# A change to a kernel

A Trainium2 kernel in raw Bass. Each change is traced through the code before it is run; then its result is given, and at the end why.

## The inputs

From the reference program:

~~~python
D_MODEL = 1024
BATCH = 1
SEQ = 512
DEPTH = 1
MIX_WIDTH = D_MODEL
ATT_WIDTH = MIX_WIDTH // 2
RWKV_WIDTH = MIX_WIDTH - ATT_WIDTH
HD_ATT = 64
H_ATT = ATT_WIDTH // HD_ATT
HD_RWKV = 64
H_RWKV = RWKV_WIDTH // HD_RWKV
Q_LORA = 256
KV_LATENT = 128
IDX_HEADS = 8
IDX_DIM = 64
TOPK_MAX = 256
Q_BLOCK = 128
NUM_BUCKETS = 32
MAX_DISTANCE = 128
DECAY_LORA = 64
AAA_LORA = 64
GATE_LORA = 160
GN_EPS = 64e-5
ATT_COLS = Q_LORA + KV_LATENT + IDX_DIM + IDX_HEADS
RWKV_COLS = 3 * RWKV_WIDTH + DECAY_LORA + AAA_LORA + GATE_LORA
IN_COLS = ATT_COLS + RWKV_COLS
D_FF = -(-8 * D_MODEL // 768) * 256
NORM_EPS = 1e-6
DEPTH_2 = 2
CHUNK = 64
RMS_EPS = 1e-6
D_FF_2 = 2816
POOL_WINDOWS = (2, 4, 8, 16)
POOL_GROUP = D_MODEL // 8
POOL_WIDTH = POOL_GROUP * len(POOL_WINDOWS)
FOX_HEADS = 8
FOX_HEAD_DIM = D_MODEL // (2 * FOX_HEADS)
FOX_WIDTH = FOX_HEADS * FOX_HEAD_DIM
AB_IN = POOL_WIDTH + 3 * FOX_WIDTH + FOX_HEADS
AB_MIX = POOL_WIDTH + FOX_WIDTH
MLA_HEADS = 16
MLA_V = 64
def setup_inputs(seed=0):
    out = dict(first_inputs(seed))
    for name, value in second_inputs(seed + 1).items():
        if name != "x":
            out[name + "_2"] = value
    return out
def setup_inputs(seed=0):
    import zlib
    import numpy as np
    out = dict(_drawn_inputs(seed))
    spreads = {}
    factors = {'mix_post_norm': 2.98,
     'ffn_post_norm': 3.696,
     'q_norm': 4.289,
     'kv_norm': 4.446,
     'idx_k_norm': 4.831,
     'w_decay_up': 8.0,
     'a0': 3.581,
     'k_k': 8.0,
     'k_a': 3.007,
     'ln_x_gain': 4.314,
     'ln_x_bias': 8.0,
     'mla_q_norm_2': 8.0,
     'mla_kv_norm_2': 8.0}
    for name, (base, spread) in spreads.items():
        noise = np.random.default_rng([zlib.crc32(name.encode()), seed]).standard_normal(out[name].shape)
        drawn = base * np.exp(spread * noise) if base else spread * noise
        out[name] = __import__('jax').numpy.asarray(drawn.astype(out[name].dtype))
    for name, factor in factors.items():
        out[name] = (out[name] * factor).astype(out[name].dtype)
    return out
~~~

## The kernel

This version passes the check below. Parts that the changes do not touch are left out, as marked.

~~~python
import math
from collections import namedtuple
from contextlib import ExitStack
import numpy as np
import concourse.bass as bass
from concourse import mybir
F32 = mybir.dt.float32
F32R = mybir.dt.float32r
I32 = mybir.dt.int32
ALU = mybir.AluOpType
ACT = mybir.ActivationFunctionType
AX = mybir.AxisListType
P = 128
# ... lines 14 to 34 left out
for _name, _n in (("ident", P), ("ones", P), ("heads", P), ("eps", 4), ("freq", 2), ("flip", P), ("eye", C), ("first", C), ("first_t", C)) + tuple(
# ... lines 36 to 39 left out
ROWS_A = (("ada_b", 48), ("mix_pre_norm", 8), ("c", 8), ("mix_post_norm", 8), ("ffn_pre_norm", 8), ("ffn_post_norm", 8),
          ("q_norm", 2), ("kv_norm", 1), ("w0", 4), ("a0", 4), ("k_k", 4), ("k_a", 4), ("r_k", 4),
          ("ln_x_gain", 4), ("ln_x_bias", 4))
ROWS_B = (("norm_ffn_2", 32), ("norm_mix_2", 16), ("norm_final_2", 8), ("mla_q_norm_2", 2), ("mla_kv_norm_2", 1),
# ... lines 44 to 54 left out
FIRST_ROWS = 3
N_A, N_B, N_1 = (sum(n for _, n in rows) for rows in (ROWS_A, ROWS_B, ROWS_A[:FIRST_ROWS]))
# ... lines 57 to 66 left out
    def add(self, name, count, src, marks=2, split=True, frees=None, halves=False):
# ... lines 68 to 76 left out
        self.slots, self.before, self.parts, self.count, self.half = [], [], [], [], []
# ... lines 78 to 110 left out
class Core:
    def __init__(self, nc, ctx, io, plan):
# ... lines 113 to 116 left out
        self.par = sb("par", [P, PAR_W])
# ... lines 118 to 126 left out
        self.banks = ctx.enter_context(nc.psum_tensor("bank", [P, 8, 512], F32))
        self.bank = [self.banks[:, i, :] for i in range(8)]
# ... lines 129 to 136 left out
    def k(self, name):
        a, b = CONST[name]
        return self.const[:, a:b]
    def p(self, name, i=0):
        return self.par[:, COL[name] + i:COL[name] + i + 1]
    def keep_clock(self, pe, bank, n):
        for _ in range(n):
            pe.matmul(bank[:, 0:P], self.k("ident"), self.k("ident"), start=True, stop=True)
# ... lines 145 to 171 left out
        self.K, self.src, self.dst, self.bank = K, src, dst, bank
# ... lines 173 to 185 left out
        K, d = self.K, self.dst
# ... lines 187 to 194 left out
        K = self.K
        K.nc.scalar.activation(K.warm[:, :], K.k("eps")[:, 0:1], ACT.Sqrt)
class Rstd:
    def __init__(self, K, st, tag, bank, out, width, sums=None):
        self.K, self.bank, self.out, self.width, self.sums = K, bank, out, width, sums
# ... lines 200 to 203 left out
        K = self.K
# ... lines 205 to 211 left out
    def spread(self, pe):
        K = self.K
        pe.wait_ge(self.s_inv, 1)
        for b in range(TB):
            last = pe.matmul(K.bank[self.out][:, b * P:(b + 1) * P], self.col[:, b:b + 1].broadcast_to([P, P]), K.k("ident"),
# ... lines 217 to 222 left out
    def __init__(self, K, st, gain, exact=False):
        self.K, self.gain, self.exact = K, gain, exact
        self.s_sq, self.s_hh, self.s_lo, self.s_acc = st.sems("next_squared", "next_high", "next_low", "next_squares_added")
    def scalar(self, k):
        K = self.K
# ... lines 228 to 232 left out
        K = self.K
# ... lines 234 to 238 left out
        K = self.K
# ... lines 240 to 246 left out
class PostNorm:
    def __init__(self, K, st, coef, acc, sq):
        self.K, self.coef, self.acc, self.sq, self.col = K, coef, acc, sq, st.sb("post_col", [P, TB])
# ... lines 250 to 252 left out
        K = self.K
# ... lines 254 to 257 left out
    def sums(self, pe, prev):
        K = self.K
# ... lines 260 to 271 left out
        for b in range(TB):
            last = pe.matmul(K.bank[5][:, b * P:(b + 1) * P], self.col[:, b:b + 1].broadcast_to([P, P]), K.k("ident"), start=True, stop=True)
        last.then_inc(self.s_spread, 1)
    def root(self, act):
        K = self.K
# ... lines 277 to 282 left out
        K = self.K
# ... lines 284 to 288 left out
        K = self.K
# ... lines 290 to 292 left out
        self.K, self.coef = K, coef
# ... lines 294 to 297 left out
        K, act = self.K, self.K.nc.scalar
# ... lines 299 to 307 left out
        K = self.K
# ... lines 309 to 314 left out
        K, c = self.K, self.coef(KD - 1)
# ... lines 316 to 330 left out
        K, last, ones = self.K, (KD - 1) % 2, self.K.k("ones")
# ... lines 332 to 348 left out
        K = self.K
# ... lines 350 to 354 left out
class MixNorm:
    def __init__(self, K, st, coef, gain, shift):
        self.K, self.coef, self.gain, self.shift = K, coef, gain, shift
        self.s_u, self.s_root, self.s_inv, self.s_post, self.s_norm, self.s_h = st.sems(
            "new_squares", "root", "inverse", "post_spread", "norm_spread", "normed")
    def spread(self, pe):
        K = self.K
        for col, bank, s, first in ((K.post_inv, 5, self.s_post, None), (K.next_inv, 7, self.s_norm, self.s_inv)):
            if first:
                pe.wait_ge(first, 1)
            for b in range(TB):
                last = pe.matmul(K.bank[bank][:, b * P:(b + 1) * P], col[:, b:b + 1].broadcast_to([P, P]), K.k("ident"), start=True, stop=True)
            last.then_inc(s, 1)
    def new_squares(self, dve):
        K, v = self.K, self.K.nc.vector
# ... lines 370 to 380 left out
        K = self.K
        act.wait_ge(self.s_u, 1)
        K.nc.scalar.activation(K.next_inv, K.next_inv, ACT.Sqrt, bias=K.k("eps")[:, 0:1], scale=1.0 / D).then_inc(self.s_root, 1)
# ... lines 384 to 387 left out
        K, v = self.K, self.K.nc.vector
# ... lines 389 to 403 left out
    def __init__(self, K, sec, st, first, defer=None, post=None, source=None, mix=None, given=None):
        self.K, self.nc, self.defer, self.source = K, K.nc, defer, source
# ... lines 406 to 428 left out
        K, s = self.K, self.K.plan.segments[name]
# ... lines 430 to 441 left out
        K, s = self.K, self.K.plan.segments[name]
# ... lines 443 to 455 left out
        K, c = self.K, self.nc.scalar.copy
# ... lines 457 to 471 left out
        K = self.K
# ... lines 473 to 480 left out
        K = self.K
# ... lines 482 to 493 left out
        K, source, c = self.K, self.source, self.nc.scalar.copy
# ... lines 495 to 505 left out
        K, source, v = self.K, self.source, self.nc.vector
# ... lines 507 to 525 left out
        K, s = self.K, self.K.plan.segments[name]
# ... lines 527 to 540 left out
        K = self.K
# ... lines 542 to 556 left out
        K, v = self.K, self.nc.vector
# ... lines 558 to 582 left out
        K = self.K
# ... lines 584 to 586 left out
        K = self.K
# ... lines 588 to 591 left out
        K = self.K
# ... lines 593 to 602 left out
        K = self.K
# ... lines 604 to 612 left out
    def feature(self, pe, k, wait, cols=slice(0, T)):
# ... lines 614 to 643 left out
    rows = list(rows)
# ... lines 645 to 682 left out
    def __init__(self, K, name, hidden=False):
        self.K, self.st, self.parts, self.act = K, stage(K, name), [], None
# ... lines 685 to 742 left out
class Modulation:
    def __init__(self, K, st, name, first, at=0, count=None, rows=(6, 7), turned=5):
        self.K, self.nc, self.name, self.first = K, K.nc, name, first
        self.seg = K.plan.segments[name]
        self.at, self.count, self.rows, self.turned = at, count or self.seg["count"], rows, turned
# ... lines 748 to 751 left out
        K = self.K
# ... lines 753 to 758 left out
        K = self.K
# ... lines 760 to 765 left out
        K = self.K
# ... lines 767 to 784 left out
    def silu(self):
        K = self.K
        self.nc.scalar.activation(K.coef[:, 0:8], K.par[:, COL["c"]:COL["c"] + 8], ACT.Silu).then_inc(self.s_silu, 1)
# ... lines 788 to 790 left out
        K = self.K
        act.wait_ge(K.tiles_done, self.seg["mark0"] + r + 1)
        self.nc.scalar.activation(self.row[:, r % 2, :], K.bank[self.rows[r % 2]][:, 0:WC], ACT.Copy).then_inc(self.s_row, 1)
    def vector(self, dve):
        K, v, mod, coef = self.K, self.nc.vector, self.K.mod, self.K.coef
        par = lambda name: K.par[:, COL[name]:COL[name] + KD]
        dve.wait_ge(self.s_turned, self.count)
        a, b = self.first + 2 * self.at, self.first + 2 * (self.at + self.count)
        v.tensor_tensor(mod[:, a:b], K.bank[self.turned][:, a:b], K.par[:, a:b], ALU.add)
        dve.drain()
        if self.first == 0:
            v.scalar_tensor_tensor(coef[:, 8:16], mod[:, 8:16], 1.0, par("mix_pre_norm"), ALU.add, ALU.mult)
class ModulationSums:
    BANK = 6
    def __init__(self, K, st, R, name, first, at, count):
        self.K, self.R, self.nc, self.first = K, R, K.nc, first
# ... lines 807 to 810 left out
    def clear(self, dve):
        K, R, v = self.K, self.R, self.nc.vector
        n = self.count
        if self.at == 0:
# ... lines 815 to 817 left out
            v.tensor_tensor(R.sel[:, :], K.k("ident")[:, 0:n], K.k("ident")[:, 32:32 + n], ALU.add)
            for g in (2, 3):
                dve.drain()
                v.tensor_tensor(R.sel[:, :], R.sel[:, :], K.k("ident")[:, 32 * g:32 * g + n], ALU.add)
# ... lines 822 to 825 left out
        K, n, last_r = self.K, self.seg["n0"] + self.at + r, self.count - 1
# ... lines 827 to 845 left out
    def vector(self, dve):
        K, n = self.K, self.count
# ... lines 848 to 851 left out
        return self.nc.vector.tensor_tensor(v(K.mod[:, a:a + 2 * n]), turned, v(K.par[:, a:a + 2 * n]), ALU.add)
    def factors(self):
        K, v, mod, coef = self.K, self.nc.vector, self.K.mod, self.K.coef
        par = lambda name: K.par[:, COL[name]:COL[name] + KD]
        v.tensor_tensor(coef[:, 16:24], mod[:, 16:24], par("mix_post_norm"), ALU.mult)
        v.scalar_tensor_tensor(coef[:, 24:32], mod[:, 32:40], 1.0, par("ffn_pre_norm"), ALU.add, ALU.mult)
        v.tensor_tensor(coef[:, 32:40], mod[:, 40:48], par("ffn_post_norm"), ALU.mult)
class FirstPart:
    GROUPS = KD // 2
    def __init__(self, K, sec, follows, M, sq, wuq, room):
        self.K, self.nc, self.M, self.sq = K, K.nc, M, sq
        st = sec.part("first")
        self.seg = K.plan.segments["mod1"]
        self.split = Split(K, sec, st, follows)
        self.hh, self.hl = self.split.hh, self.split.hl
        self.rows, self.root, self.row = st.sb("rows", [P, 2, P]), st.sb("root", [P, TB]), (M.wa, M.g)
        rkv = M.rkv[:, :, :].rearrange("p a b -> p (a b)")
        self.xin = rkv[:, 0:TB * D].rearrange("p (t n) -> p t n", n=D)
        words = 2 * O_R
        flat = (rkv[:, 8 * T:8 * T + words], rkv[:, 8 * T + D:8 * T + D + words], wuq[:, :, :].rearrange("p a b -> p (a b)")[:, 0:words],
                room[:, 0:2, :].rearrange("p a b -> p (a b)")[:, 0:words])
        self.raw, self.iwt = flat, room[:, :, :].rearrange("p a b -> p (a b)")[0:8, 3 * T + KD * 72:4 * T + KD * 72]
        self.wh, self.wl = ([w[:, 1, j * D:j * D + words] for j in range(2)] for w in (sec.wh, sec.wl))
        self.s_x, self.s_w = [st.sem(f"x_in{t}") for t in range(TB)], [st.sem(f"latent_weights_in{j}") for j in range(self.GROUPS)]
        (self.s_ident, self.s_zero, self.s_rows1, self.s_rows2, self.s_turn1, self.s_turn2, self.s_par, self.s_clear, self.s_silu, self.s_root, self.s_inv,
         self.s_spread) = st.sems("ident", "rows_zero", "first_rows", "late_rows", "first_rows_turned", "late_rows_turned", "par", "mod_cleared", "silu_c",
                                  "root", "inverse", "spread")
        (self.s_xt, self.s_xv, self.s_xa, self.s_row, self.s_turned, self.s_h, self.s_hh, self.s_lo, self.s_wh, self.s_wl, self.s_done, self.s_latent,
         self.s_latent_sq) = st.sems("x_turned", "x_vector", "x_scalar", "mod_row", "mod_turned", "feature", "feature_high", "feature_low", "latent_high",
                                     "latent_low", "rows_multiplied", "latents_out", "latents_squared")
        self.first = None
        sec.add(self)
    def rows_in(self, e, which, group, at, sem):
        n = 0
        for name, cnt in group:
            for dst, src in param_rows(self.K.io, name, cnt, self.rows, which, at):
                e.dma_start(dst, src).then_inc(sem, 16)
                n += 1
            at += cnt
        return n
    def weights_in(self, sp, j):
        w_in = self.K.io["w_in"][0].rearrange("(k p) n -> p k n", p=P)
        sp.dma_start(self.raw[j].rearrange("p (k n) -> p k n", n=O_R), w_in[:, 2 * j:2 * j + 2, 0:O_R]).then_inc(self.s_w[j], 16)
    def sync(self, sp):
        K, io, early = self.K, self.K.io, CONST["freq"][1]
        sp.dma_start(K.const[:, 0:early], io["const"][:, 0:early]).then_inc(self.s_ident, 16)
        K.stream(sp, 2)
        for t in range(TB):
            sp.dma_start(self.xin[:, t, :], io["x"][0, t * P:(t + 1) * P, :]).then_inc(self.s_x[t], 16)
        self.weights_in(sp, 0)
        K.stream(sp, 4)
        self.weights_in(sp, 1)
        sp.wait_ge(self.s_zero, 1)
        self.n_late = self.rows_in(sp, 0, ROWS_A[FIRST_ROWS:], N_1, self.s_rows2) + self.rows_in(sp, 1, ROWS_B, 0, self.s_rows2)
        K.stream(sp, 6)
        self.weights_in(sp, 2)
        K.stream(sp, 8)
        self.weights_in(sp, 3)
        sp.dma_start(K.const[:, early:CONST_W], io["const"][:, early:CONST_W]).then_inc(K.const_in, 16)
    def tensor(self, pe):
        K = self.K
        def turn_x(k, t):
            return pe.transpose(K.bank[k % 4][:, t * P:(t + 1) * P], self.xin[:, t, k * P:(k + 1) * P], K.k("ident"))
        def spread():
            pe.wait_ge(self.s_inv, 1)
            for b in range(TB):
                last = pe.matmul(K.bank[4][:, b * P:(b + 1) * P], self.root[:, b:b + 1].broadcast_to([P, P]), K.k("ident"), start=True, stop=True)
            last.then_inc(self.s_spread, 1)
        def modulation(j):
            for c in range(2):
                n = self.seg["n0"] + 2 * j + c
                K.wait_loaded(pe, n)
                w = K.raw(n).rearrange("p (k n) -> p k n", n=WC)
                for half in range(2):
                    for g in range(4):
                        k = 4 * half + g
                        last = pe.matmul(K.bank[6 + j % 2][32 * g:32 * g + 1, c * WC:(c + 1) * WC], K.coef[:, k:k + 1], w[:, k, :],
                                         start=half == 0, stop=half == 1)
                last.then_inc(K.tiles_done, 1)
        def turn(j):
            pe.wait_ge(self.s_row, j + 1)
            for m in range(4):
                at = 8 * (m // 2) + 2 * j + m % 2
                last = pe.matmul(K.bank[5][:, at:at + 1], self.row[j % 2][:, m * P:(m + 1) * P], K.k("ones")[:, 0:1], start=True, stop=True)
            last.then_inc(self.s_turned, 1)
        def late_rows():
            pe.wait_ge(self.s_rows2, 16 * self.n_late)
            pe.transpose(K.bank[5][:, P:P + N_A], self.rows[0:N_A, 0, :], K.k("ident")[0:N_A, 0:N_A])
            pe.transpose(K.bank[5][:, 2 * P:2 * P + N_B], self.rows[0:N_B, 1, :], K.k("ident")[0:N_B, 0:N_B]).then_inc(self.s_turn2, 1)
        def row(k):
            if k % 2 == 0:
                pe.wait_ge(self.s_wl, k // 2 + 1)
            pe.wait_ge(self.s_lo, k + 1)
            wh, wl = (w[k // 2 % 2].rearrange("p (k n) -> p k n", n=O_R)[:, k % 2, :] for w in (self.wh, self.wl))
            xh, xl = self.hh[:, k, :], self.hl[:, k, :]
            for p, (w, x) in enumerate(((wh, xh), (wh, xl), (wl, xh))):
                for m, (a, n) in enumerate(LATENT):
                    last = pe.matmul(K.bank[m][0:n, :], w[:, a:a + n], x, start=k == 0 and p == 0, stop=k == KD - 1 and p == 2)
            last.then_inc(self.s_done, 1)
        pe.wait_ge(self.s_ident, 16)
        pe.wait_ge(self.s_rows1, 16 * FIRST_ROWS)
        pe.wait_ge(self.s_zero, 1)
        pe.transpose(K.bank[5][:, 0:N_1], self.rows[0:N_1, 0, :], K.k("ident")[0:N_1, 0:N_1]).then_inc(self.s_turn1, 1)
        pe.wait_ge(self.s_par, 1)
        pe.wait_ge(self.s_clear, 2)
        pe.wait_ge(self.s_silu, 1)
        modulation(0)
        for t in range(TB):
            pe.wait_ge(self.s_x[t], 16)
            for k in range(4):
                last = turn_x(k, t)
                if t == TB - 1:
                    last.then_inc(self.s_xt, 1)
            if t == 0:
                turn(0)
        for k in range(4, KD):
            pe.wait_ge(self.s_xv, k - 3)
            for t in range(TB):
                last = turn_x(k, t)
            last.then_inc(self.s_xt, 1)
        spread()
        pe.wait_ge(self.s_xv, KD - 2)
        pe.wait_ge(self.s_xa, 2)
        K.keep_clock(pe, K.bank[3], 8)
        for j in range(self.GROUPS):
            row(2 * j)
            if j == 0:
                modulation(1)
# ... lines 980 to 986 stand in the diff
    def scalar(self, act):
        K, a = self.K, self.nc.scalar
        def square(t):
            act.wait_ge(self.s_x[t], 16)
            a.activation(K.h[:, 2 * t:2 * t + 2, :].rearrange("p a b -> p (a b)"), self.xin[:, t, :], ACT.Square, accum_out=K.x_squares[:, t:t + 1])
        def row_out(j):
            act.wait_ge(K.tiles_done, self.seg["mark0"] + 2 * j + 2)
            if j >= 2:
                act.wait_ge(self.s_turned, j - 1)
            a.copy(self.row[j % 2][:, :], K.bank[6 + j % 2][:, :]).then_inc(self.s_row, 1)
        act.wait_ge(self.s_zero, 1)
        self.rows_in(act, 0, ROWS_A[:FIRST_ROWS], 0, self.s_rows1)
        act.wait_ge(self.s_par, 1)
        a.activation(K.coef[:, 0:8], K.par[:, COL["c"]:COL["c"] + 8], ACT.Silu).then_inc(self.s_silu, 1)
        a.activation(K.warm[:, :], K.k("eps")[:, 0:1], ACT.Sqrt)
        row_out(0)
        for t in range(TB):
            square(t)
        act.drain()
        a.activation(self.root[:, :], K.x_squares, ACT.Sqrt, bias=K.k("eps")[:, 0:1], scale=1.0 / D).then_inc(self.s_root, 1)
        for k in (4, 5):
            act.wait_ge(self.s_xt, k + 1)
            a.copy(K.x[:, k, :], K.bank[k % 4][:, :]).then_inc(self.s_xa, 1)
        for j in range(self.GROUPS):
            if j:
                row_out(j)
            act.wait_ge(self.s_w[j], 16)
            if j >= 2:
                act.wait_ge(self.s_done, 2 * j - 2)
            a.copy(self.wh[j % 2], self.raw[j]).then_inc(self.s_wh, 1)
            for k in (2 * j, 2 * j + 1):
                act.wait_ge(self.s_h, k + 1)
                a.copy(self.hh[:, k, :], K.h[:, k, :]).then_inc(self.s_hh, 1)
        self.split.high(act, *self.follow)
        for n, latent in enumerate((self.M.cq[:, 0, :], self.M.cq[:, 1, :], self.M.ckv[:, :], self.M.ik[:, :])):
            act.wait_ge(self.s_latent, n + 1)
            a.activation(self.sq[n], latent, ACT.Square).then_inc(self.s_latent_sq, 1)
    def vector(self, dve):
        K, v, M, mod, coef = self.K, self.nc.vector, self.M, self.K.mod, self.K.coef
        def x_out(k):
            dve.wait_ge(self.s_xt, k + 1)
            v.tensor_copy(K.x[:, k, :], K.bank[k % 4][:, :]).then_inc(self.s_xv, 1)
        def normed(k):
            if k in (4, 5):
                dve.wait_ge(self.s_xa, k - 3)
            v.tensor_tensor(K.h[:, k, :], K.x[:, k, :], K.bank[4][:, :], ALU.mult)
        def modulation(j):
            dve.wait_ge(self.s_turned, j + 1)
            pair = lambda x: x[:, 0:16].rearrange("p (a k) -> p a k", a=2)[:, :, 2 * j:2 * j + 2]
            v.tensor_tensor(pair(mod), pair(K.bank[5]), pair(K.par), ALU.add)
            dve.drain()
            at = COL["mix_pre_norm"] + 2 * j
            v.scalar_tensor_tensor(coef[:, 8 + 2 * j:10 + 2 * j], mod[:, 8 + 2 * j:10 + 2 * j], 1.0, K.par[:, at:at + 2], ALU.add, ALU.mult)
            dve.drain()
        def feature(k):
            v.tensor_scalar(K.h[:, k, :], K.h[:, k, :], coef[:, 8 + k:9 + k], mod[:, k:k + 1], ALU.mult, ALU.add).then_inc(self.s_h, 1)
        def low(k):
            dve.wait_ge(self.s_hh, k + 1)
            v.tensor_tensor(self.hl[:, k, :], K.h[:, k, :], self.hh[:, k, :].bitcast(F32), ALU.subtract).then_inc(self.s_lo, 1)
        def weights_low(j):
            dve.wait_ge(self.s_wh, j + 1)
            v.tensor_tensor(self.wl[j % 2], self.raw[j], self.wh[j % 2].bitcast(F32), ALU.subtract).then_inc(self.s_wl, 1)
        v.memset(self.rows[:, :, :], 0.0).then_inc(self.s_zero, 1)
        for b in (6, 7):
            v.memset(K.bank[b][:, :], 0.0).then_inc(self.s_clear, 1)
        dve.wait_ge(self.s_turn1, 1)
        v.tensor_copy(K.par[:, 0:N_1], K.bank[5][:, 0:N_1]).then_inc(self.s_par, 1)
        for k in range(4):
            x_out(k)
        dve.wait_ge(self.s_root, 1)
        v.reciprocal(self.root[:, :], self.root[:, :]).then_inc(self.s_inv, 1)
        for k in (6, 7):
            x_out(k)
        dve.wait_ge(self.s_spread, 1)
        for k in range(2):
            normed(k)
        for j in range(self.GROUPS):
            modulation(j)
            feature(2 * j)
            feature(2 * j + 1)
            weights_low(j)
            low(2 * j)
            low(2 * j + 1)
# ... lines 1070 to 1075 stand in the diff
        self.split.low(dve, *self.follow)
        dve.wait_ge(self.s_done, KD)
        for n, latent in enumerate((M.cq[:, 0, :], M.cq[:, 1, :], M.ckv[:, :])):
            v.tensor_copy(latent, K.bank[n][:, :]).then_inc(self.s_latent, 1)
        for half in (slice(0, 64), slice(64, P)):
            v.tensor_copy(M.ik[half, :], K.bank[3][0:64, :])
        v.tensor_copy(self.iwt, K.bank[3][64:72, :])
        dve.drain().then_inc(self.s_latent, 1)
    def gpsimd(self, pool):
        pass
THIRDS = (4, 4, 3)
LAG = 3
def ffn_chunk(g, u, d, c):
    t, r = divmod(c, 12)
    ups = 2 * THIRDS[t]
    if r < ups:
        return (g, u)[r % 2][:, :, (r // 2) * WC + 4 * WC * t:(r // 2 + 1) * WC + 4 * WC * t]
    return d[:, 8 * t:8 * t + ups, (r - ups) * WC:(r - ups + 1) * WC]
def ffn_part(K, sec, name, residual, defer=None, ahead=None, exact=False, post=None, sums=None, mix=None):
    nc, plan = K.nc, K.plan
    st = sec.part(name)
    S = Split(K, sec, st, name, defer, post, mix=mix)
    ah, al, g, a = sec.act
    s_raw, s_gate, s_silu, s_act, s_al, s_free, s_sq, s_acc = st.sems("gate_out", "gate_scaled", "silu", "act", "act_low", "out_read", "out_squared", "squares_added")
    early = (2,) if post or mix else (1,)
    nxt = Ahead(K, st, ahead, exact) if ahead else None
    thirds = [(t, 12 * t, 8 * t, steps) for t, steps in enumerate(THIRDS)]
    end = plan.segments[name]["count"]
    words = lambda c: 2 * THIRDS[2] * WC if c >= end - 4 else SLOT
    def sync(sp):
        K.stream(sp, plan.end(name) + RING)
    def tensor(pe):
        two = lambda w, l, k: [(w[:, k, m * P:(m + 1) * P], l[:, k, m * P:(m + 1) * P]) for m in range(2)]
        def first_chunks():
            K.keep_clock(pe, K.bank[0], 10 if mix else 8)
            gate, up = S.chunk(pe, name, 0, WC), None
            for n in range(KD + LAG):
                if mix and n in (2, 3):
                    K.keep_clock(pe, K.bank[2], 7 if n == 2 else 3)
                if n < KD:
                    for last in product3_row(pe, [K.bank[0][:, :], K.bank[1][:, :]], two(*gate, n), S.feature(pe, n, True), n):
                        last.then_inc(K.tiles_done, 1)
                if n >= LAG:
                    k = n - LAG
                    up = up or S.chunk(pe, name, 1, WC)
                    if post and k == KD - 2:
                        S.deferred_sum(pe)
                    for last in product3_row(pe, [K.bank[2][:, :], K.bank[3][:, :]], two(*up, k), S.feature(pe, k, False), k):
                        last.then_inc(K.tiles_done, 1)
        S.sums(pe)
        if post or mix:
            first_chunks()
        for t, c0, i0, steps in thirds:
            for p in range(steps):
                for which in range(2):
                    c, i = c0 + 2 * p + which, i0 + 2 * p
                    if c < 2 and (post or mix):
                        continue
                    wh, wl = S.chunk(pe, name, c, WC)
                    if post and c == 2:
                        pe.wait_ge(s_raw, 2)
                    elif i >= 2:
                        pe.wait_ge(s_act if which else s_gate if defer else s_silu, i)
                    for last_m in product3_two(pe, [K.bank[2 * which + m][:, :] for m in range(2)],
                                               [(two(wh, wl, k), lambda k=k: S.feature(pe, k, c == 0)) for k in range(KD)]):
                        last_m.then_inc(K.tiles_done, 1)
            nf = 2 * steps
            def hidden(f, wait):
                if wait:
                    pe.wait_ge(s_al, i0 + f + 1)
                return ah[:, f, :], al[:, f, :]
            for d in range(4):
                wh, wl = S.chunk(pe, name, c0 + nf + d, WC)
                if 8 * t + 2 * d >= 4:
                    pe.wait_ge(s_free, 8 * t + 2 * d - 2)
                for last_m in product3_two(pe, [K.bank[4 + 2 * (d % 2) + m][:, :] for m in range(2)],
                                           [(two(wh, wl, f), lambda f=f: hidden(f, d == 0)) for f in range(nf)]):
                    last_m.then_inc(K.tiles_done, 1)
    def scalar(act):
        S.squares(act)
        if mix:
            S.mix_scalar(act, name)
        else:
# ... lines 1159 to 1274 left out
def linear_part(K, sec, name, tiles, banks=8, scalar=lambda t: t % 2 == 1, extra=None, source=None, defer=None, ahead=None, sums=None, shift=0, given=None):
# ... lines 1276 to 1281 left out
    S = Split(K, sec, st, tiles[0][0], defer, source=source, given=given)
# ... lines 1283 to 1402 left out
def scaled(K, dst, scale=None):
# ... lines 1404 to 1408 left out
def feature_pairs(c0, rows=P):
# ... lines 1410 to 1429 left out
def finish_part(K, sec, gain):
# ... lines 1431 to 1469 left out
    def tensor(pe):
        def turn(n, ks):
            half, t = pieces[n]
            for k in ks:
                last = pe.transpose(K.bank[4 * half + t][:, (k % 4) * P:(k % 4) * P + P], h[k][:, t * P:(t + 1) * P], K.k("ident"))
# ... lines 1475 to 1504 left out
def in_proj_stage(K, M, room, wuq, wiq):
# ... lines 1506 to 1513 left out
    def pairs(c0, rows=P):
# ... lines 1515 to 1519 left out
    for n, (seg, m, width, rows, dst) in enumerate((("in_lora", 0, WC, P, M.wa), ("in_lora", 1, WC, P, M.g), ("in_lora2", 0, 32, 32, M.g2))):
# ... lines 1521 to 1542 left out
    def sums():
# ... lines 1544 to 1548 left out
        for b in range(TB):
            last = pe.transpose(K.bank[7][:, 480 + 8 * b:488 + 8 * b], box["iwt"][:, b * P:(b + 1) * P], K.k("ident")[0:8, 0:8])
# ... lines 1551 to 1560 left out
    def spread(at, bank):
        for b in range(TB):
            last = pe.matmul(K.bank[bank][:, b * P:(b + 1) * P], box["col"][:, at + b:at + b + 1].broadcast_to([P, P]), K.k("ident"), start=True, stop=True)
# ... lines 1564 to 1570 left out
        for n, gain, bank in ((0, K.p("q_norm", 0), 6), (1, K.p("q_norm", 1), 6), (2, K.p("kv_norm"), 7)):
# ... lines 1572 to 1626 left out
    def before(dve):
        nc.vector.memset(box["part"][:, :, 0:1], 0.0).then_inc(box["zero"], 1)
        nc.vector.tensor_scalar(K.coef[:, 40:55], K.par[:, COL["mu_rkv"]:COL["mu_rkv"] + 15], -1.0, 1.0, ALU.mult, ALU.add)
# ... lines 1630 to 1666 left out
def dsa_front_stage(K, A, M, y):
    nc, io = K.nc, K.io
    with stage(K, "front") as st:
# ... lines 1670 to 1683 left out
        idt = K.k("ident")
# ... lines 1685 to 1877 left out
def attention_stage(K, name, H, rows, q, k, v, vw, dest, bias=None, prep=None, decay=None, loads=None):
# ... lines 1879 to 1882 left out
    with stage(K, name) as st:
        S = st.sb("S", [P, 6, T])
# ... lines 1885 to 1908 left out
        with nc.Block() as block:
# ... lines 1910 to 1914 left out
            def _(pe):
                for j in range(NP + 3):
# ... lines 1917 to 1930 left out
                    if 2 <= j <= NP + 1:
                        for m in (2 * j - 4, 2 * j - 3):
# ... lines 1933 to 1935 left out
                            for s in range(items[m][1] + 1):
                                last = pe.transpose(K.bank[4 + m % 2][:, s * P:(s + 1) * P], S[:, m % 6, s * P:(s + 1) * P], K.k("ident"))
# ... lines 1938 to 2063 left out
        self.K, self.nc, self.M, self.A, self.block = K, K.nc, M, A, block
# ... lines 2065 to 2070 left out
        bank = self.banks[0]
# ... lines 2072 to 2132 left out
        self.K, self.first = K, first
        flat = K.banks.rearrange("p b n -> p (b n)")
        both = flat[:, first * 512:first * 512 + 1024].rearrange("p (z m b t) -> p m b z t", z=2, m=2, t=C)
# ... lines 2136 to 2142 left out
        for rows, cols, out, bank, at in self.blocks(by_chunk):
# ... lines 2144 to 2148 left out
        for rows, cols, out, bank, at in self.blocks(by_chunk):
# ... lines 2150 to 2152 left out
def flip(K, pe, bank, x):
    for b in range(TB):
        last = pe.transpose(bank[:, b * P:(b + 1) * P], x[:, b * P:(b + 1) * P], K.k("ident"))
    return last
def turn_blocks(K, pe, bank, x):
    for c in range(NCH):
        cols = slice(c * C, (c + 1) * C)
        for half in HALVES:
            last = pe.matmul(bank[half, cols], x[half, cols], K.k("ident")[half, half], start=True, stop=True)
# ... lines 2162 to 2182 left out
def rwkv_round_stage(K, M, A, R, rnd, y, loads):
# ... lines 2184 to 2187 left out
    with stage(K, f"rwkv{rnd}") as st:
        root, oka = st.sb("root", [P, 2, 8]), st.sb("oka", [P, 2])
        S = st.sb("state", [P, 2, 2, HD])
# ... lines 2191 to 2211 left out
        with nc.Block() as block:
# ... lines 2213 to 2218 left out
            def _(pe):
# ... lines 2220 to 2233 left out
                for e in range(2):
                    pe.wait_ge(s_inv, e + 1)
                    for b in range(TB):
                        for h, hh in enumerate(HALVES):
                            last = pe.matmul(K.bank[2 + e][hh, b * P:(b + 1) * P],
                                             root[:, e, 2 * b + h:2 * b + h + 1].broadcast_to([P, HD]), K.k("ident"), start=True, stop=True)
# ... lines 2240 to 2416 left out
                    v.tensor_tensor(W[e]("K"), key(e), W[e]("rk"), ALU.mult).then_inc(s_late, 1)
# ... lines 2418 to 2582 left out
def ab_in_stage(K, B, gain, y):
# ... lines 2584 to 2639 left out
        S = box["split"]
# ... lines 2641 to 2663 left out
    def forget_out():
        dve.wait_ge(box["mask"], 16)
        one_hot, pick, e = K.k("ident")[0:104, :], box["pick"], box["e"]
# ... lines 2667 to 2796 left out
        self.K, self.nc = K, K.nc
# ... lines 2798 to 2837 left out
        self.K.released[n] = (self.s_low, len(self.items))
# ... lines 2839 to 2872 left out
    def product(self, pe, i, out, feats, start, rows=range(4), stop=True, shared=False):
# ... lines 2874 to 2893 left out
        self.K, self.st, self.parts = K, stage(K, name), []
# ... lines 2895 to 2900 left out
        K = self.K
# ... lines 2902 to 2912 left out
class NextOperands:
    ITEMS = 4
    def __init__(self, K, st, sec, gain):
        self.K, self.nc, self.sec, self.gain = K, K.nc, sec, gain
# ... lines 2917 to 2923 left out
        K, k = self.K, n // 2 + 4 * (n % 2)
# ... lines 2925 to 2928 left out
        K = self.K
# ... lines 2930 to 2933 left out
        K = self.K
# ... lines 2935 to 2943 left out
        K, v, f, t = self.K, self.nc.vector, self.f[q % 2], self.t[q % 2]
# ... lines 2945 to 3025 left out
        K = self.K
# ... lines 3027 to 3035 left out
        K = self.K
# ... lines 3037 to 3041 left out
        K = self.K
# ... lines 3043 to 3047 left out
    def spread(self, pe):
        K = self.K
        pe.wait_ge(self.s_inv, 1)
        for b in range(TB):
            last = pe.matmul(K.bank[7][:, b * P:(b + 1) * P], self.col[:, b:b + 1].broadcast_to([P, P]), K.k("ident"), start=True, stop=True)
        last.then_inc(self.s_spread, 1)
    def factors(self, act):
        K = self.K
# ... lines 3056 to 3117 left out
class PostOperands(NextOperands):
# ... lines 3119 to 3127 left out
        K = self.K
# ... lines 3129 to 3140 left out
    def post_tensor(self, pe):
        K = self.K
# ... lines 3143 to 3152 left out
        for b in range(TB):
            last = pe.matmul(K.bank[5][:, b * P:(b + 1) * P], self.post_col[:, b:b + 1].broadcast_to([P, P]), K.k("ident"), start=True, stop=True)
# ... lines 3155 to 3157 left out
        K, v = self.K, self.nc.vector
# ... lines 3159 to 3182 left out
        K = self.K
# ... lines 3184 to 3235 left out
def ffn_blocks(K, sec, name, ahead, operands=False, exact=False, plain_tiles=PLAIN):
# ... lines 3237 to 3254 left out
    bank = lambda e, m: K.bank[4 + 2 * (e % 2) + m][:, :]
# ... lines 3256 to 3271 left out
        def plain(n, u, p, rows=range(4)):
# ... lines 3273 to 3309 left out
        for rows in [range(q, q + 1) for q in range(4)] if post else [range(3), range(3, 4)]:
# ... lines 3311 to 3446 left out
def mla_in_blocks(K, sec, R, gain):
# ... lines 3448 to 3468 left out
    def tensor(pe):
# ... lines 3470 to 3495 left out
        for at, bank in ((0, 4), (4, 7)):
            for b in range(TB):
                ins = pe.matmul(K.bank[bank][:, b * P:(b + 1) * P], col[:, at + b:at + b + 1].broadcast_to([P, P]), K.k("ident"),
# ... lines 3499 to 3551 left out
        for n, bank, used in ((0, 0, 4), (1, 1, 4), (2, 2, 6)):
# ... lines 3553 to 3559 left out
        for n, (gain_n, bank) in enumerate(((K.p("mla_q_norm_2", 0), 4), (K.p("mla_q_norm_2", 1), 4), (K.p("mla_kv_norm_2"), 7))):
# ... lines 3561 to 3695 left out
def build(nc, io):
# ... lines 3697 to 3749 left out
    with ExitStack() as ctx:
        K = Core(nc, ctx, io, plan)
        par, coef, mod = K.p, K.coef, K.mod
        gain = lambda name, at=0: lambda i: par(name, at + i)
# ... lines 3754 to 3782 left out
def const_table():
# ... lines 3784 to 3789 left out
    put("ident", i == j)
# ... lines 3791 to 3842 left out
~~~

## The check

Each version is built for the chip and then run in the instruction-level simulator with its race detector on. The run must end, and the outputs must be finite and agree with the reference within bounds. A version can fail by a data race, a semaphore race, a deadlock, NaN or inf, wrong values, a read of memory that it has not written, or a refusal by the build. The simulator fills memory that was never written with NaN and refuses most reads of bytes that still belong to an earlier tile. The race detector takes semaphore waits and drains, with what follows from them, as order. Queue order serves between TensorE's matmuls and transposes, except in the row-tile case below; on another engine it does not order a compute instruction's write after an earlier compute instruction's read, whatever the distance. It also counts as data races, when nothing orders them, two engines on one PSUM bank and 32-partition quadrant, reads included; two matmuls from different row tiles of one tiling mode into one bank and quadrant; and two Pool instructions in which different Q7 cores both read or both write the same 16 partitions, the cores being counted from each operand's start partition. A wait on an engine's compute instruction covers its earlier compute instructions. Most reads of SBUF or PSUM bytes last written under another tensor's name are refused, padding included.

## Change 1, to the kernel above

~~~diff
--- before.py
+++ after.py
@@ -980,7 +980,7 @@
             if j + 1 < self.GROUPS:
                 turn(j + 1)
             row(2 * j + 1)
-            if j == 0:
+            if j == 1:
                 late_rows()
             if j + 2 < self.GROUPS:
                 modulation(j + 2)
@@ -1070,6 +1070,7 @@
             if j == 0:
                 for k in range(2, KD):
                     normed(k)
+            if j == 2:
                 dve.wait_ge(self.s_turn2, 1)
                 v.tensor_copy(K.par[:, N_1:N_A], K.bank[5][:, P + N_1:P + N_A])
                 v.tensor_copy(K.par[:, P:P + N_B], K.bank[5][:, 2 * P:2 * P + N_B])
~~~

### Trace

1. The hunks.
 - Hunk 1 (`tensor` of `FirstPart`): `late_rows()` moves from trip j=0 to trip j=1. It touches bank 5 columns from P on, `self.rows`, and `s_rows2` and `s_turn2`.
 - Hunk 2 (`vector`): `normed(2..7)` stays at j=0. The wait on `s_turn2` and the copies from bank 5 into `K.par` move to the end of trip j=2.

2. Sizes first. `GROUPS = KD // 2` is 4, as `ROWS_A` gives `mix_pre_norm` 8 columns. N_1 = 48+8+8 = 64. N_A = 64 + 8+8+8+2+1+28 = 119. The transposes write `K.bank[5][:, P:P + N_A]` and `K.bank[5][:, 2 * P:2 * P + N_B]`, so both cover all 128 partitions and hence all four quadrants of bank 5. The reads and writes at columns 0:16 of bank 5 (`turn`, `modulation` on the vector side) share that bank and those quadrants.

3. TensorE order after the change:
 - j=0: row(0), modulation(1), turn(1), row(1), modulation(2).
 - j=1: row(2), turn(2), row(3), late_rows, modulation(3).
 - j=2: row(4), turn(3), row(5).
 - j=3: row(6), row(7).

 VectorE order:
 - j=0: modulation(0), feature 0 and 1, weights_low(0), low(0), low(1), normed(2..7).
 - j=1: modulation(1), features, weights_low(1), low(2), low(3).
 - j=2: modulation(2), features, weights_low(2), low(4), low(5), then `dve.wait_ge(self.s_turn2, 1)` and the two copies.
 - j=3: modulation(3) and the rest.

4. Deadlock? `late_rows` waits `s_rows2` at 16·n_late, met by the SP queue's DMAs. Those need only `s_zero` and the earlier stream entries, whose internals are left out. row(3) needs `s_lo` 4, given by low(3), which no longer sits behind `s_turn2`. The VectorE wait on `s_turn2` in trip 2 needs late_rows, which needs row(3) and those DMAs. After it, modulation(3) needs `s_turned` 4 from turn(3), which needs row(4), hence `s_lo` 5 from low(4), which is before the wait. No cycle appears.

5. Does anything read the late `K.par` columns earlier than the moved copy? In this loop, `modulation(j)` reads columns 0:16 of `K.par` and `mix_pre_norm`, which lie in the first 64 columns filled by the `s_turn1` copy. The new copies still precede the code after the loop. Nothing unwritten is read in the printed part.

6. Is the write of `late_rows` ordered against VectorE's `modulation(2)`? That reads bank 5 in `v.tensor_tensor(pair(mod), pair(K.bank[5]), pair(K.par), ALU.add)` after `dve.wait_ge(self.s_turned, 3)`. The third increment comes from turn(2), which TensorE issues before row(3) and late_rows. So VectorE may run modulation(2) as soon as low(3) is issued and turn(2) is done.
 - From the other side, the last VectorE event that late_rows waits for is low(3), through row(3)'s `pe.wait_ge(self.s_lo, k + 1)` with value 4. low(3) precedes modulation(2).
 - `s_rows2` comes from DMAs and says nothing of VectorE. `s_turn2` is awaited only after modulation(2).
 - So no wait orders the pair either way: a TensorE write and a VectorE read on bank 5, all quadrants. Disjoint columns do not help. The Trainium skill, in its PSUM page, says two engines on one bank and quadrant raise a collision even at disjoint columns, so the guard has to be by bank and quadrant.

7. Did the earlier placement close this? There late_rows followed row(1), hence low(1), and VectorE's next bank-5 access was the copy after `s_turn2`, with modulation(1) behind that. The wait stood between. Moving it to trip 2's end leaves modulation(2) exposed.

8. And turn(3) against the copies? turn(3) writes bank 5 columns 6, 7, 14 and 15 after row(4), which waits `s_lo` 5, given by low(4). Its other wait, `s_row` 4, comes from ScalarE's row_out(3), which waits `tiles_done` and `s_turned` 2. Neither involves the copies. VectorE issues the copies after low(5), with only `s_turn2`. So TensorE writing turn(3) and VectorE reading bank 5 columns P.. and 2P.. are unordered too. Formerly the next turn, turn(2), came after row(2) and hence low(2), which VectorE ran after the copies.

9. Remaining: turn(2) against modulation(1). row(2) needs low(2), after modulation(1), so that pair is ordered. The transposes' operands and shapes are unchanged and legal.

10. Weighing: two unordered TensorE/VectorE pairs on bank 5, late_rows with modulation(2) and turn(3) with the `K.par` copies, are present on every schedule as missing order. Values would likely be right since the columns are disjoint, and no hang is seen. The forecast is a PSUM bank conflict reported as a data race, first at late_rows against modulation(2).

Verdict before the run: it fails with a data race (chance of passing: 3 in 100).

### Result

The version failed with a data race.

~~~text
PsumBankConflict: PSUM bank conflict (core 0): DVE READ(bank) and the earlier PE WRITE(bank) both use PSUM bank 5, partitions 0-31, and nothing orders them: the earlier instruction is PE instruction #155 and engine DVE is only synchronized with PE instructions through #141.
Prior Instruction I-316 :  PE Matmult out=[dt.float32@bank_set+2816:[[4096, 128], [1, 80]]] in=[dt.float32@const_set:[[1798, 80], [1, 80]], dt.float32@first_rows_set+128:[[256, 80], [1, 128]]] start_tensor_calc=True stop_tensor_calc=True is_transpose=True tile_size=(128, 128) tile_position=(0, 0)  update:S[first_late_rows_turned]++1
Current Instruction I-1042 : DVE TensorTensor wait:S[first_mod_turned]>=3 out=[dt.float32@mod_set+4:[[48, 128], [8, 2], [1, 2]]] in=[dt.float32@bank_set+2564:[[4096, 128], [8, 2], [1, 2]], dt.float32@par_set+4:[[208, 128], [8, 2], [1, 2]]] op=AluOpType.add 
~~~

## Trying a fix

Step 6 found it. The DVE read at 2564 is bank 5 column 4, `modulation(2)`; PE #155 at 2816 is column 256, the `N_B` transpose. #141 ends turn(2), so #142-155 are unwaited. Moving the `s_turn2` block to trip 1's end guards this and step 8's pair.

~~~diff
--- before.py
+++ after.py
@@ -1071,5 +1071,5 @@
                 for k in range(2, KD):
                     normed(k)
-            if j == 2:
+            if j == 1:
                 dve.wait_ge(self.s_turn2, 1)
                 v.tensor_copy(K.par[:, N_1:N_A], K.bank[5][:, P + N_1:P + N_A])
~~~

The `s_turn2` wait now stands before `modulation(2)`, and the copies before low(4), which turn(3) awaits through row(4). late_rows needs only low(3), issued before that wait, and the DMAs, so no cycle appears. late_rows keeps its postponed place and the `K.par` copies stay one trip later than originally. Two vector trips with drains still follow them. Left-out code is the small remaining risk; a pass is expected. Chance of passing: 95 in 100.

The patched version passed the check.

The run confirms that the patched version passes; it was not run on a chip. The patch cures the fault. It gives up the copies' move to trip 2, and `modulation(2)` can no longer overlap `late_rows()`. "late_rows needs only low(3)" and the DMAs is false: queue order also puts it behind `modulation(2)`'s loads and turn(2)'s `s_row` 3. ScalarE gives that without the copies, so no cycle follows.

## Why change 1 failed

The PSUM page gives the rule: two engines on one bank and 32-partition quadrant need an order, even at disjoint columns. Before change 1, row(1)'s wait for low(1) put `modulation(0)` ahead of the transposes, and the `s_turn2` wait put them ahead of `modulation(1)`.

A chip is exposed too: by that page an actual overlap raises `PSUM_COLLISION`, and colliding reads mostly return wrong data.

The trace in hindsight. Step 6 decided it. Its clause that `s_rows2` "says nothing of VectorE" is too wide: `sync` waits for `s_zero`, VectorE's first memset, before it issues those DMAs. That memset comes long before `modulation(2)`, so the missing order stands. Step 8's second pair also holds, though the message does not name it.

Step 10 is false for a chip in "Values would likely be right since the columns are disjoint": where the accesses overlap, colliding reads mostly return wrong data at disjoint columns too. The simulator did not run past the stop, so it shows nothing of the values there.

Step 4 rested partly on left-out stream code. Step 5 placed the `K.par` columns by `ROWS_A` order, though `COL` is left out. The failing run settles neither. The patched version, which keeps `late_rows()` in trip 1 and waits for `s_turn2` one trip earlier, did not hang.

To carry over. When a change moves a TensorE write and its VectorE wait to later trips of a loop, check every other access to that PSUM bank in the trips between, by bank and quadrant rather than by column.
